# A change to a kernel

A Trainium2 kernel in Tile. Each change is traced through the code before it is run; then its result is given, and at the end why.

## The inputs

From the reference program:

~~~python
D_MODEL = 1024
BATCH = 1
SEQ = 256
DEPTH = 2
CTX_LEN = 256
GRID_W = 64
ATTN_HEADS = 8
ATTN_KV_HEADS = 2
HEAD_DIM = 64
WINDOW = 128
WBLOCK = 128
ROPE_THETA = 10000.0
HG_HEADS = 4
HG_DK = 128
HG_DV = 128
HG_CHUNK = 64
N_EXPERTS = 16
EXPERT_FF = 1024
CAPACITY_FACTOR = 2
N_MOD = 6
LN_EPS = 1e-6
DEEPNORM_ALPHA = (2 * DEPTH) ** 0.25
DEEPNORM_BETA = (8 * DEPTH) ** -0.25
ATTN_Q_DIM = ATTN_HEADS * HEAD_DIM
ATTN_KV_DIM = ATTN_KV_HEADS * HEAD_DIM
HG_K_DIM = HG_HEADS * HG_DK
HG_V_DIM = HG_HEADS * HG_DV
IN_SIZES = (ATTN_Q_DIM, ATTN_KV_DIM, ATTN_KV_DIM, HG_K_DIM, HG_K_DIM, HG_K_DIM, HG_V_DIM, HG_V_DIM, D_MODEL, D_MODEL)
IN_DIM = sum(IN_SIZES)
kernel_name = 'hybrid_swa_hgrn2_ecmoe_diffusion_block'
_drawn_inputs = setup_inputs
def setup_inputs(seed: int = 0) -> dict:
    key = jax.random.key(seed)
    ks = jax.random.split(key, 24)
    f32 = jnp.float32
    def nrm(k, shape, scale):
        return jax.random.normal(k, shape, f32) * scale
    D = D_MODEL
    return {
        'x': nrm(ks[0], (BATCH, SEQ, D), 1.0),
        'c': nrm(ks[1], (BATCH, D), 1.0),
        'ctx': nrm(ks[2], (BATCH, CTX_LEN, D), 1.0),
        'c_ctx': nrm(ks[3], (D,), 1.0),
        'w_mod': nrm(ks[4], (DEPTH, D, N_MOD * D), D ** -0.5),
        'b_mod': nrm(ks[5], (DEPTH, N_MOD * D), 0.02),
        'w_in': nrm(ks[6], (DEPTH, D, IN_DIM), D ** -0.5),
        'attn_sink': nrm(ks[7], (DEPTH, ATTN_HEADS), 1.0),
        'hgrn_lb_fw': nrm(ks[8], (DEPTH, HG_K_DIM), 0.5),
        'hgrn_lb_bw': nrm(ks[9], (DEPTH, HG_K_DIM), 0.5),
        'hgrn_norm_g': 1.0 + nrm(ks[10], (DEPTH, HG_V_DIM), 0.02),
        'w_branch_attn': nrm(ks[11], (DEPTH, ATTN_Q_DIM, D), DEEPNORM_BETA * ATTN_Q_DIM ** -0.5),
        'w_branch_hgrn': nrm(ks[12], (DEPTH, HG_V_DIM, D), DEEPNORM_BETA * HG_V_DIM ** -0.5),
        'w_out': nrm(ks[13], (DEPTH, D, D), DEEPNORM_BETA * D ** -0.5),
        'w_router': nrm(ks[14], (DEPTH, D, N_EXPERTS), D ** -0.5),
        'w_gate': nrm(ks[15], (DEPTH, N_EXPERTS, D, EXPERT_FF), D ** -0.5),
        'w_up': nrm(ks[16], (DEPTH, N_EXPERTS, D, EXPERT_FF), D ** -0.5),
        'w_down': nrm(ks[17], (DEPTH, N_EXPERTS, EXPERT_FF, D), DEEPNORM_BETA * EXPERT_FF ** -0.5),
        'ln_g': 1.0 + nrm(ks[18], (DEPTH, 2, D), 0.02),
        'ln_b': nrm(ks[19], (DEPTH, 2, D), 0.02),
    }
def setup_inputs(seed=0):
    import zlib
    import numpy as np
    out = dict(_drawn_inputs(seed))
    spreads = {}
    factors = {'ctx': 10.899,
     'b_mod': 4.84,
     'attn_sink': 48.417,
     'hgrn_lb_fw': 22.03,
     'hgrn_lb_bw': 8.0,
     'hgrn_norm_g': 34.956}
    for name, (base, spread) in spreads.items():
        noise = np.random.default_rng([zlib.crc32(name.encode()), seed]).standard_normal(out[name].shape)
        drawn = base * np.exp(spread * noise) if base else spread * noise
        out[name] = jnp.asarray(drawn.astype(out[name].dtype))
    for name, factor in factors.items():
        out[name] = (out[name] * factor).astype(out[name].dtype)
    return out
~~~

## The kernel

This version passes the check below. Parts that the changes do not touch are left out, as marked.

~~~python
import itertools
import math
from contextlib import ExitStack
import numpy as np
import concourse.bass as bass
import concourse.tile as tile
from concourse import mybir
from concourse._compat import with_exitstack
F32 = mybir.dt.float32
F32R = mybir.dt.float32r
I32 = mybir.dt.int32
AF = mybir.ActivationFunctionType
ALU = mybir.AluOpType
AX = mybir.AxisListType
PSUM = bass.MemoryType.PSUM
D = 1024
KT = D // 128
DEPTH = 2
HEADS = 8
DH = 64
NE = 16
CAP = 32
FF = 1024
HH = 4
IN_DIM = 5376
EPS = 1e-6
ALPHA = (2 * DEPTH) ** 0.25
O_QA, O_KA, O_VA, O_QH, O_ZF, O_ZB, O_IH, O_GH, O_GA, O_GB = (
    0, 512, 640, 768, 1280, 1792, 2304, 2816, 3328, 4352)
C_ID, C_ROT, C_COS, C_SIN, C_WM, C_TRI, C_ONE, C_IOTA, C_SEL, C_SUM, C_END = (
    0, 128, 256, 512, 768, 1024, 1152, 1280, 1312, 1408, 1424)
NEG = -1.0e30
PRI = 100
CH = 150
SPOTS = 24
LATE = (8, 8)
WMP = 12
AHEAD = (2, 7)
EARLY = ((7,),(7,))
# ... lines 40 to 75 left out
def _dram(t, offset, pattern):
    return bass.AP(tensor=t.tensor, offset=t.offset + offset, ap=pattern)
def _view(t, offset, pattern):
    return bass.AP(tensor=t.tensor, offset=t.offset + offset, ap=[list(t.ap[0])] + pattern)
class HL:
    def __init__(self, hi, lo):
        self.hi, self.lo = hi, lo
    def __getitem__(self, k):
        return HL(self.hi[k], self.lo[k])
@with_exitstack
def tile_kernel(ctx, tc, x, c, ctx_in, c_ctx, w_mod, b_mod, w_in, attn_sink, lb_fw, lb_bw, norm_g,
                w_br_a, w_br_h, w_out, w_router, w_gate, w_up, w_down, ln_g, ln_b, cst_d, msk_d, out):
    nc = tc.nc
    mm = nc.tensor.matmul
    def pool(stack, name, bufs=1, **kw):
        return stack.enter_context(tc.tile_pool(name=name, bufs=bufs, reuse_waits="tile", **kw))
    P = pool(ctx, "P")
    T = pool(ctx, "T")
    PS = ctx.enter_context(tc.tile_pool(name="PS", bufs=1, space=PSUM))
    def ps(tag, bufs):
        return PS.tile([128, 512], F32, name=tag, tag=tag, bufs=bufs)
    def acc():
        return ps("acc", 2)
    def tr():
        return ps("tr", 1)
    def hsb():
        return ps("hs", 1)
    def ob():
        return ps("o", 1)
    def mdb():
        return ps("md", 1)
    turn = [0]
    def tr3():
        turn[0] += 1
        return (tr, hsb, mdb)[turn[0] % 3]()
    def scb():
        return ps("sc", 2)
    def t2(name, tag="t2", bufs=2):
        return T.tile([128, 512], F32, name=name, tag=tag, bufs=bufs)
    def te(name):
        return t2(name, "te", 2)
    def tp(name):
        return t2(name, "tp", 1)
    def in_order(chain, ins):
        if chain:
            tc.add_manual_dep(ins.ins, chain[0].ins.name,
                              mybir.DependencyInfo(mybir.DependencyClass.NoSync, mybir.DependencyReason.DATA),
                              reason="order")
        chain[:] = [ins]
    def mm3(p, a, b, start, stop, **kw):
        mm(p, a.hi, b.hi, start=start, stop=False, **kw)
        mm(p, a.hi, b.lo, start=False, stop=False, **kw)
        mm(p, a.lo, b.hi, start=False, stop=stop, **kw)
# ... lines 129 to 132 left out
    cst = P.tile([128, C_END], F32, name="cst")
    in_order(first, nc.sync.dma_start(cst[:, :128], cst_d[:, :128]))
    ident = cst[:, C_ID:C_ID + 128]
    nhalf = P.tile([128, 8], F32, name="nhalf")
    nc.gpsimd.memset(nhalf, -0.5)
    neg = P.tile([128, 1], F32, name="neg")
    nc.gpsimd.memset(neg, -1.0)
    pt = tr()
    nc.tensor.transpose(pt[:, :16], crow, ident[:16, :16])
    ccol = P.tile([128, 16], F32, name="ccol")
    nc.vector.tensor_copy(ccol, pt[:, :16])
    scol = P.tile([128, KT, 32], F32, name="scol")
    nc.gpsimd.memset(scol, 0.0)
    sg = P.tile([128, 16], F32, name="sg")
# ... lines 147 to 149 left out
    msk = P.tile([128, 6, 32], I32, name="msk")
    nc.gpsimd.dma_start(msk.rearrange("p b c -> p (b c)"), msk_d)
    sink = P.tile([128, DEPTH, HEADS], F32, name="sink")
# ... lines 153 to 156 left out
    pt = ob()
    nc.tensor.transpose(pt[:, :24], rows, ident[:24, :24])
    cols = P.tile([128, 24], F32, name="cols")
    nc.vector.tensor_copy(cols, pt[:, :24])
    ng = cols[:, 16:24]
    lbc = P.tile([128, 2, HH], F32, name="lbc")
    olb = P.tile([128, 2, HH], F32, name="olb")
    lt = P.tile([128, 4, 2, HH], F32, name="lt")
# ... lines 165 to 176 left out
    MT = {l: P.tile([128, 12, 4, 2], F32, name=f"modT{l}") for l in range(DEPTH)}
    BM = P.tile([128, DEPTH, 12, 4], F32, name="bmod")
    brow = t2("brow")[:96, :128]
    nc.gpsimd.dma_start(brow, _dram(b_mod, 0, [[128, 96], [1, 128]]))
    pt = ob()
    nc.tensor.transpose(pt[:, :96], brow, ident[:96, :96])
    nc.vector.tensor_copy(BM.rearrange("p l q m -> p (l q m)"), pt[:, :96])
    for sec in (1, 4):
        v = BM[:, :, 2 * sec:2 * sec + 2]
        nc.vector.tensor_scalar(v, v, 1.0, None, op0=ALU.add)
    def mod_cols(l, pm, a, q0, dq, ns):
        nc.vector.tensor_copy(a, pm[:, 0:256])
        pt = mdb()
        for m in range(2):
            nc.tensor.transpose(pt[:, 128 * m:128 * m + 128], a[:, 128 * m:128 * m + 128], ident)
        pv = pt[:, 0:256].rearrange("p (m q j r) -> p q j m r", m=2, q=2, j=2)
        for s in range(ns):
            for q in range(2):
                nc.vector.tensor_tensor(MT[l][:, q0 + dq * q, :, s].rearrange("p (j m) -> p j m", j=2), pv[:, q, :, :, s],
                                        BM[:, l, q0 + dq * q].rearrange("p (j m) -> p j m", j=2), op=ALU.add)
    def mod_first(M0, g):
        pm = mdb()
        for k in range(KT):
            w = M0.tile([128, 1024], F32, name="wmod", bufs=8)
            in_order(first, nc.sync.dma_start(w.rearrange("p (a n) -> p a n", a=2),
                                              _dram(w_mod, k * 128 * 6 * D + 512 * g, [[6 * D, 128], [D, 2], [1, 512]])))
            for j in range(4):
                mm(pm[32 * j:32 * j + 32, 0:256], scol[:, k, :], w[:, 256 * j:256 * j + 256],
                   start=(k == 0), stop=(k == KT - 1))
        mod_cols(0, pm, t2("row")[:, 0:256], g, 2, 2)
    def mod_steps(l, q0, ns):
        state = {}
        def load(k, md):
            w = md.tile([128, 1024], F32, name="wmod", tag="wmod", bufs=2)
            ins = nc.sync.dma_start(w, _dram(w_mod, l * D * 6 * D + k * 128 * 6 * D + 512 * q0, [[6 * D, 128], [1, 1024]]))
            if first:
                in_order(first[:], ins)
            state[k] = w
        def work(k, md):
            if k == 0:
                state["p"] = mdb()
            pm, w = state["p"], state.pop(k)
            for j in range(4):
                mm(pm[32 * j:32 * j + 32, 0:256], scol[:, k, :], w[:, 256 * j:256 * j + 256],
                   start=(k == 0), stop=(k == KT - 1))
            if k < KT - 1:
                return
            mod_cols(l, pm, md.tile([128, 256], F32, name="mrow", tag="mrow", bufs=1), q0, 1, ns)
        return [(lambda md, k=k: load(k, md), lambda md, k=k: work(k, md)) for k in range(KT)]
    def mcol(l, sec, k, s):
        return MT[l][:, 2 * sec + k // 4, k % 4, s:s + 1]
    def bcast_rows(l, sec, dst, S, after=()):
        for s in range(S):
            for h in range(2):
                p = tr3()
                for m in range(4):
                    ins = nc.tensor.transpose(p[:, 128 * m:128 * m + 128],
                                              MT[l][:, 2 * sec + h, m, s:s + 1].to_broadcast([128, 128]), ident)
                    if after:
                        in_order(list(after), ins)
                nc.scalar.copy(dst[:, s, 512 * h:512 * h + 512], p)
    pows = []
    def ln_stats(src, n):
        st = T.tile([128, 2, 6], F32, name="st", tag="st" + n, bufs=2)
        mv = T.tile([128, 3], F32, name="mv", tag="mv" + n, bufs=3)
        for h in range(2):
            nc.vector.bn_stats(st[:, h], src[:, 512 * h:512 * h + 512])
        nc.vector.bn_aggr(mv[:, 0:2], st)
        nc.vector.tensor_scalar(mv[:, 2:3], mv[:, 1:2], EPS, None, op0=ALU.add)
        pows.append(nc.gpsimd.tensor_tensor(mv[:, 2:3], mv[:, 2:3], nhalf[:, 0:1], op=ALU.pow))
        return mv[:, 0:1], mv[:, 2:3]
    def ln_plain(dst, src, act=False):
        mu, r = ln_stats(src, "p")
        if act:
            m = T.tile([128, 1], F32, name="mr", tag="mr", bufs=2)
            nc.gpsimd.tensor_tensor(m, mu, r, op=ALU.mult)
            pows.append(nc.gpsimd.tensor_tensor(m, m, neg, op=ALU.mult))
            nc.scalar.activation(dst, src, AF.Identity, bias=m, scale=r)
        else:
            nc.vector.tensor_scalar(dst, src, mu, r, op0=ALU.subtract, op1=ALU.mult)
    def ln_params(l, i, dst, after=None):
        for d, src in zip(dst, (ln_g, ln_b)):
            if after:
                in_order(after, nc.sync.dma_start(d, _dram(src, (2 * l + i) * D, [[0, 128], [1, D]])))
            else:
                nc.gpsimd.dma_start(d, _dram(src, (2 * l + i) * D, [[0, 128], [1, D]]))
    def ln_affine(dst, src, lnp, share=False):
        mu, r = ln_stats(src, "a")
        nc.vector.scalar_tensor_tensor(dst, src, mu, lnp[0], op0=ALU.subtract, op1=ALU.mult)
        if share:
            nc.scalar.mul(dst, dst, r)
            nc.gpsimd.tensor_add(dst, dst, lnp[1])
        else:
            nc.vector.scalar_tensor_tensor(dst, dst, r, lnp[1], op0=ALU.mult, op1=ALU.add)
    def transposed(xh, s, k, sink_fn, p):
        for j in range(2):
            for i in range(2):
                nc.tensor.transpose(p[:, 256 * j + 128 * i:256 * j + 128 * i + 128],
                                    xh(2 * s + i)[:, 128 * (k + j):128 * (k + j) + 128], ident)
        for j in range(2):
            sink_fn(k + j, p[:, 256 * j:256 * j + 256], j)
    def modulate(eng, o, i, l, sec_sh, sec_sc, k, s):
        if eng:
            nc.vector.tensor_scalar(o, i, mcol(l, sec_sc, k, s), mcol(l, sec_sh, k, s), op0=ALU.mult, op1=ALU.add)
        else:
            nc.scalar.activation(o, i, AF.Identity, bias=mcol(l, sec_sh, k, s), scale=mcol(l, sec_sc, k, s))
    def to_uT(l, uT, xh, streams, banks=None, ks=range(0, KT, 2)):
        for k in ks:
            for s in streams:
                u = te("u")
                def sink_fn(kk, p, j):
                    modulate(j, u[:, 256 * j:256 * j + 256], p, l, 0, 1, kk, s)
                transposed(xh, s, k, sink_fn, banks[(k // 2 + 2 * s) % 4]() if banks else (tr, hsb, scb, scb, ob, acc)[(k + s) % 6]())
                d = uT[:, k:k + 2, 256 * s:256 * s + 256]
                uv = u.rearrange("p (a b) -> p a b", a=2)
                nc.scalar.copy(d.hi, uv)
                sub = nc.vector.tensor_sub(d.lo, uv, d.hi)
        return sub
    XX = []
    ready = []
    sX, sZ = ExitStack(), ExitStack()
    def new_X():
        for i, v in enumerate((x, ctx_in)):
            XP = pool(sX if i else ctx, f"X{i}", side="right")
            xt = XP.tile([128, 2, D], F32, name=f"X{i}")
            nc.gpsimd.dma_start(xt, _dram(v, 0, [[D, 128], [128 * D, 2], [1, D]]))
            XX.extend(xt[:, j, :] for j in range(2))
        return XX
    def xh_first(s0):
        L = pool(s0, "L0")
        xh0 = L.tile([128, 4, D], F32, name="xh0")
        for t in range(4):
            xi = L.tile([128, D], F32, name="xi", bufs=4)
            nc.scalar.dma_start(xi, (x if t < 2 else ctx_in)[0, 128 * (t % 2):128 * (t % 2) + 128, :])
            ln_plain(xh0[:, t, :], xi)
        return lambda t: xh0[:, t, :]
    def front(l, fillers, X=None, finish=None):
        last = l == DEPTH - 1
        S = 1 if last else 2
        NT = 2 * S
        TQ = 128 * NT
        wbase = l * D * IN_DIM
        st = ExitStack()
        HLp = pool(st, f"HL{l}")
        RW = pool(st, f"RW{l}")
        WM = pool(st, f"WM{l}")
        sU, sC = ExitStack(), ExitStack()
        def raw(name):
            return RW.tile([128, 2048], F32, name=name, tag="raw", bufs=3 if last else 2)
        todo = [0, 0]
        ahead = AHEAD[l]
        late = fillers[len(fillers) - LATE[l]:]
        fillers = fillers[:len(fillers) - LATE[l]]
        nfill = len(fillers)
        behind = []
        def filler(f):
            if f:
                f[0](WM)
                behind.append(f[1])
            if len(behind) > 0 or not f and behind:
                behind.pop(0)(WM)
        def fill():
            todo[0] += 1
            while fillers and todo[1] * SPOTS < (todo[0] - 2) * nfill:
                filler(fillers.pop(0))
                todo[1] += 1
        H = pool(st, f"H{l}")
        U = pool(sU, f"U{l}")
        attnT = H.tile([128, 4, TQ], F32, name="attnT", tag="attnT")
        hgT = H.tile([128, 4, TQ], F32, name="hgT")
        qT = H.tile([128, 4, TQ], F32, name="qT", tag="qT")
        uT = HL(*(U.tile([128, KT, 512], F32R, name="uT" + n) for n in "hl"))
        def split(w, k, Z=None, busy=None):
            n = w.shape[1]
            hi = (Z or HLp).tile([128, 2048], F32R, name="wh", tag="wh", bufs=2)[:, :n]
            lo = (Z or HLp).tile([128, 2048], F32R, name="wl", tag="wl", bufs=2)[:, :n]
            for i, eng in enumerate((nc.gpsimd if busy else nc.vector, nc.gpsimd)):
                r = slice(n // 2 * i, n // 2 * i + n // 2)
                nc.scalar.copy(hi[:, r], w[:, r])
                ins = eng.tensor_sub(lo[:, r], w[:, r], hi[:, r])
                if busy:
                    in_order([busy], ins)
            return HL(*(v.rearrange("p (k n) -> p k n", k=k) for v in (hi, lo)))
        def cols_tile(*segs, busy=None):
            fill()
            w = raw("win")
            wv = w.rearrange("p (k n) -> p k n", k=KT)
            o = 0
            for off, n in segs:
                ins = nc.sync.dma_start(wv[:, :, o:o + n], _dram(w_in, wbase + off, [[IN_DIM, 128], [128 * IN_DIM, KT], [1, n]]))
                in_order(first[:], ins)
                o += n
            return split(w, KT, None, busy)
        def fm(w, j, n, p=None):
            p = acc() if p is None else p
            for k in range(KT):
                mm3(p[:, :n], w[:, k, 128 * j:128 * j + 128], uT[:, k, 0:n], k == 0, k == KT - 1)
            return p
        def hg_q(h, w, j):
            p = fm(w, j, TQ)
            q = C.tile([128, TQ], F32, name="qraw", bufs=2)
            sgt = t2("sgt")
            nc.scalar.activation(sgt[:, :TQ], p[:, :TQ], AF.Sigmoid)
            nc.vector.tensor_mul(q, p[:, :TQ], sgt[:, :TQ])
            return q
        def hg_z(h, d, w, j, K, F):
            p = fm(w, j, 512)
            nc.scalar.activation(F[:, d], p, AF.Sigmoid)
            nc.scalar.activation(K[:, d], p, AF.Sigmoid, scale=-1.0)
            if l > 0:
                dd = 1 - d
                nc.vector.tensor_scalar(F[:, d], F[:, d], olb[:, dd, h:h + 1], lbc[:, dd, h:h + 1],
                                        op0=ALU.mult, op1=ALU.add)
                nc.vector.tensor_scalar(K[:, d], K[:, d], olb[:, dd, h:h + 1], None, op0=ALU.mult)
        def hg_chain(h, q, K, F):
            Q = C.tile([128, 2, TQ], F32, name="Q")
            Dg = C.tile([128, NT, 32], F32, name="Dg")
            AT = C.tile([128, NT, 128], F32, name="AT", bufs=2)
            A1 = C.tile([128, S, 2, 128], F32, name="A1")
            A2 = C.tile([128, 2, 256], F32, name="A2")
            def mask(i):
                return msk[:, i, None, :].to_broadcast([128, NT, 32])
            def sums(Pr, sel, p, start, stop):
                pr = Pr.rearrange("p (t b u) -> p b t u", b=4, u=32)
                for b in range(4):
                    mm(p[32 * b:32 * b + 32, 0:32 * NT].rearrange("p (t u) -> p t u", u=32),
                       cst[:, C_SEL + 32 * sel:C_SEL + 32 * sel + 32], pr[:, b], start=start, stop=stop)
            def take(i, p):
                pv = p[:, :32 * NT].rearrange("p (t u) -> p t u", u=32)
                if i == 0:
                    nc.vector.tensor_tensor(Dg, pv, mask(0), op=ALU.mult)
                else:
                    nc.vector.copy_predicated(Dg, mask(i), pv)
# ... lines 410 to 417 left out
            def update(m):
                f, nf = Fm[0], 512 // m
                if m < 128:
# ... lines 421 to 425 left out
                    fn = C.tile([128, 2, nf // 2], F32, name=f"F{2 * m}")
# ... lines 427 to 447 left out
            for i, m in ((3, 4), (4, 8), (5, 16)):
                KM = tp("KM")[:, :TQ]
# ... lines 450 to 502 left out
        def hg_out(h, A, ihv):
# ... lines 504 to 514 left out
            hg = C.tile([128, TQ], F32, name="hg")
            nc.scalar.activation(hg, p[:, :TQ], AF.Square)
            r = T.tile([128, 4], F32, name="hr", tag="hr", bufs=2)[:, :NT]
# ... lines 518 to 524 left out
            nc.vector.scalar_tensor_tensor(hgT[:, h, :], p[:, :TQ], ng[:, 4 * l + h:4 * l + h + 1], hgT[:, h, :],
                                           op0=ALU.mult, op1=ALU.mult)
        def rope(dst, praw):
            qr = t2("qr")
            nc.scalar.copy(qr[:, 0:256], praw)
            p = tr()
            mm(p[:, :256], cst[:, C_ROT:C_ROT + 128], qr[:, 0:256], start=True, stop=True)
            nc.vector.tensor_tensor(qr[:, 256:512], p[:, :256], cst[:, C_SIN:C_SIN + 256], op=ALU.mult)
            nc.gpsimd.tensor_mul(qr[:, 0:256], qr[:, 0:256], cst[:, C_COS:C_COS + 256])
            nc.vector.tensor_add(dst, qr[:, 0:256], qr[:, 256:512])
        def attention(s, i2, qT, kT, va):
# ... lines 536 to 540 left out
            for g in range(2):
                eT = C.tile([128, 4, 4, 128], F32, name="eT")
                for i in range(4):
# ... lines 544 to 551 left out
                    v4 = T.tile([128, 6], F32, name="v4", tag="v4", bufs=4)
# ... lines 553 to 574 left out
        def chains():
            nonlocal C, kT, va, ihv
            C = pool(sC, f"C{l}")
            kT = C.tile([128, 4, 512], F32, name="kT")
            va = C.tile([128, 4, 128], F32, name="va")
            ihv = C.tile([128, 4, 512], F32, name="ihv")
        def blk_gate(h, w, j):
            p = fm(w, j, TQ)
            nc.scalar.activation(hgT[:, h, :], p[:, :TQ], AF.Sigmoid)
            nc.vector.tensor_mul(hgT[:, h, :], hgT[:, h, :], p[:, :TQ])
        def blk_ka(w, j):
            p = fm(w, j, 512)
            kr = t2("kr")
            rope(kr[:, 0:256], p[:, 0:256])
            nc.scalar.copy(kr[:, 256:512], p[:, 256:512])
            for g in range(2):
                for h in range(2):
                    (nc.scalar.copy if h else nc.vector.tensor_copy)(kT[64 * h:64 * h + 64, 2 * g + h, :],
                                                                     kr[64 * g:64 * g + 64, :])
        def blk_va(w, j):
            p = fm(w, j, 512)
            vr = t2("vr")
            nc.scalar.copy(vr, p)
            pt = tr()
            for t in range(4):
                nc.tensor.transpose(pt[:, 128 * t:128 * t + 128], vr[:, 128 * t:128 * t + 128], ident)
            nc.vector.tensor_copy(va.rearrange("p a b -> p (a b)"), pt)
        def blk_qa(i, w, j):
            p = fm(w, j, TQ)
            rope(qT[:, i, 0:256], p[:, 0:256])
            if S == 2:
                nc.scalar.copy(qT[:, i, 256:512], p[:, 256:512])
        def blk_ih(j, w):
            for t in range(4):
                p = acc()
                for k in range(KT):
                    mm3(p[:, :256], uT[:, k, 128 * t:128 * t + 128], w[:, k, :], k == 0, k == KT - 1)
                nc.scalar.copy(ihv[:, t, 256 * j:256 * j + 256], p[:, :256])
        def head_in(h):
            K = C.tile([128, 2, 512], F32, name="K", bufs=2)
            F = C.tile([128, 2, 512], F32, name="F", bufs=2)
# ... lines 616 to 622 left out
            with tc.high_priority(offset=CH):
                A = hg_chain(h, q, K, F)
            blk_gate(h, w, 1)
            return A
        def kv_in():
            nc.gpsimd.memset(kT[64:128, 0:4:2, :], 0.0)
            nc.gpsimd.memset(kT[0:64, 1:4:2, :], 0.0)
            w = cols_tile((O_KA, 256))
            blk_ka(w, 0)
            blk_va(w, 1)
        def q_in(i):
            w = cols_tile((O_QA + 256 * i, 256), busy=marks[i] if marks else None)
            for j in range(2):
                blk_qa(2 * i + j, w, j)
        def ih_in(i):
            blk_ih(i, cols_tile((O_IH + 256 * i, 256)))
# ... lines 639 to 656 left out
        def gate(b, n2):
            w = cols_tile(((O_GA, O_GB)[b] + 128 * n2, 256))
            for j in range(2):
                p = fm(w, j, TQ)
                v = H.tile([128, TQ], F32, name="sgs", tag="sgs", bufs=2 * ahead)
                nc.scalar.activation(v, p[:, :TQ], AF.Sigmoid)
                sgs[b, n2 + j] = v
        order = [(b, n2) for n2 in range(0, KT, 2) for b in range(2)]
        pending = list(order)
        def next_gate():
            gate(*pending.pop(0))
        att = lambda s, i: attention(s, i, qT, kT, va) if s < S else None
        A = {}
# ... lines 670 to 719 left out
        X = X or new_X()
        TG = TQ // 2
        yin = {}
        for g in (1, 0):
            Y = pool(sR, f"Y{g}{l}", side="right")
            yin[g] = HL(*(Y.tile([128, KT, TG], F32R, name="yin" + n) for n in "hl"))
        sG = ExitStack()
        G = pool(sG, f"G{l}", side="right")
        ah = []
        for b, src in enumerate((attnT, hgT)):
            v = HL(G.tile([128, 4, TQ], F32R, name=f"ah{b}h"),
                   H.tile([128, 4, TQ], F32R, name=f"ah{b}l", tag=("qT", "attnT")[b]))
# ... lines 732 to 736 left out
        def branch(b, n2):
# ... lines 738 to 742 left out
            for j in range(2):
                p = acc()
                for i in range(4):
                    mm3(p[:, :TQ], w[:, i, 128 * j:128 * j + 128], ah[b][:, i, :], i == 0, i == 3)
                y = te("y")[:, :TQ] if b else t2("y")[:, :TQ]
                nc.vector.tensor_mul(y, sgs[b, n2 + j], p[:, :TQ])
                if b == 0:
                    ys[j] = y
                else:
                    nc.gpsimd.tensor_add(y, ys[j], y)
                    for g in range(2):
                        yg, d = y[:, TG * g:TG * g + TG], yin[g][:, n2 + j, :]
                        nc.scalar.copy(d.hi, yg)
                        nc.vector.tensor_sub(d.lo, yg, d.hi)
        wo = {}
        def out_w(h, kh):
            w = raw("wo")
            nc.sync.dma_start(w.rearrange("p (k n) -> p k n", k=4),
                              _dram(w_out, l * D * D + 512 * kh * D + 512 * h, [[D, 128], [128 * D, 4], [1, 512]]))
            wo[h, kh] = split(w, 4, None if h else WO)
        for i, bn in enumerate(order):
            if 0 < i <= len(order) - ahead:
                next_gate()
                if i == len(order) - ahead:
                    sU.close()
                    WO = pool(st, f"WO{l}")
# ... lines 769 to 772 left out
        for h in range(2):
            for kh in range(2):
                if (h, kh) not in wo:
                    out_w(h, kh)
        while fillers or behind:
            filler(fillers.pop(0) if fillers else None)
        g1b = raw("g1b").rearrange("p (s n) -> p s n", s=2)
        bcast_rows(l, 2, g1b, S)
        lnp = raw("lnp").rearrange("p (s n) -> p s n", s=2)
        lnp = (lnp[:, 0, :], lnp[:, 1, :])
        ln_params(l, 0, lnp)
        for t, h in ((0, 0), (1, 0), (0, 1), (1, 1), (2, 0), (3, 0), (2, 1), (3, 1)) if S == 2 else ((0, 0), (0, 1), (1, 0), (1, 1)):
            p = acc()
            hs = slice(512 * h, 512 * h + 512)
            g, o = divmod(128 * t, TG)
            for k in range(KT):
                mm3(p, yin[g][:, k, o:o + 128], wo[h, k // 4][:, k % 4, :], k == 0, k == KT - 1)
            nc.vector.tensor_mul(p, p, g1b[:, t // 2, hs])
            nc.vector.scalar_tensor_tensor(X[t][:, hs], X[t][:, hs], ALPHA, p, op0=ALU.mult, op1=ALU.add)
            if h:
                ln_affine(X[t], X[t], lnp)
        while late or behind:
            filler(late.pop(0) if late else None)
        return X, sR, st
    def moe(l, X, M, slots):
        last = l == DEPTH - 1
        S = 1 if last else 2
        NT = 2 * S
        loads = []
        def eload(src, e):
            ts = []
            for h in range(4):
                w = next(slots)()
                w = w.rearrange("p (k n) -> p k n", k=2)
                in_order(loads, nc.sync.dma_start(w, _dram(src, (l * NE + e) * D * FF + 256 * h * FF, [[FF, 128], [128 * FF, 2], [1, FF]])))
                ts.append(w)
            return ts
        def wrow(ts, k):
            return ts[k // 2][:, k % 2]
        xh, xs = M["xh"], M["xs"]
        wr = tp("wr").rearrange("p (s k e) -> p s k e", s=2, k=KT)
        wraw = t2("wraw")[:, :KT * 32].rearrange("p (k e) -> p k e", e=32)
        nc.gpsimd.memset(wraw, 0.0)
        nc.gpsimd.dma_start(wraw[:, :, 0:NE], _dram(w_router, l * D * NE, [[NE, 128], [128 * NE, KT], [1, NE]]))
        pl = tr()
        bcol = T.tile([128, 2], F32, name="bcol", tag="bcol")
        for s in range(S):
            for h in range(2):
                nc.gpsimd.tensor_tensor(wr[:, s, 4 * h:4 * h + 4], wraw[:, 4 * h:4 * h + 4],
                                        MT[l][:, 8 + h, :, s, None].to_broadcast([128, 4, 32]), op=ALU.mult)
            for k in range(KT):
                j = k % 4
                mm(pl[32 * j:32 * j + 32, s:s + 1], wraw[:, k], MT[l][:, 6 + k // 4, j, s:s + 1], start=(k == j), stop=(k > j))
        nc.vector.tensor_copy(bcol[:, 0:S], pl[:, 0:S])
        iota = cst[:, None, None, C_IOTA:C_IOTA + CAP].to_broadcast([128, 2, 4, CAP])
        def route(s):
            pb = hsb if s else tr
            pl = pb()
            aff = T.tile([128, 2, NE], F32, name="aff", tag="aff", bufs=2)
            wk = t2("wk")[:NE, :]
            afT, wk = wk[:, 0:256], wk[:, 256:512]
            for i in range(2):
                t = 2 * s + i
                ln_plain(xh[:, t, :], X[t], i == 0)
                for h in range(2):
                    p = scb()
                    for m in range(4):
                        nc.tensor.transpose(p[:, 128 * m:128 * m + 128], xh[:, t, 512 * h + 128 * m:512 * h + 128 * m + 128], ident)
                    u = te("u2")
                    (nc.vector.tensor_copy if h else nc.scalar.copy)(u, p)
                    for m in range(4):
                        mm(pl[32 * m:32 * m + 32, 128 * i:128 * i + 128], wr[:, s, 4 * h + m], u[:, 128 * m:128 * m + 128],
                           start=(h == 0), stop=(h == 1))
                lT = te("lT")[:, :128]
                nc.vector.tensor_scalar(lT, pl[:, 128 * i:128 * i + 128], bcol[:, s:s + 1], None, op0=ALU.add)
                o = pl[:, 256 + NE * i:256 + NE * i + NE]
                mm(o, lT, cst[:, C_SUM:C_SUM + NE], start=True, stop=True)
                r4 = T.tile([128, 4], F32, name="r4", tag="r4", bufs=2)
                nc.vector.tensor_reduce(r4[:, 0:1], o, axis=AX.X, op=ALU.max, negate=True)
                nc.scalar.activation(aff[:, i], o, AF.Exp, bias=r4[:, 0:1], accum_out=r4[:, 1:2])
                nc.vector.reciprocal(r4[:, 2:3], r4[:, 1:2])
                nc.vector.tensor_scalar(aff[:, i], aff[:, i], r4[:, 2:3], None, op0=ALU.mult)
                pt = ob()
                nc.tensor.transpose(pt[:NE, :128], aff[:, i, :], ident)
                nc.vector.tensor_copy(afT[:, 128 * i:128 * i + 128], pt[:NE, :128])
            mx = T.tile([NE, 8], F32, name="mx", tag="mx", bufs=2)
            cur = afT
            for _ in range(CAP // 8):
                nc.vector.max(mx, cur)
                nc.vector.match_replace(wk, mx, cur, -1.0)
# ... lines 863 to 865 left out
            nc.vector.tensor_mul(wk, wk, afT)
            pt = pb()
            for i in range(2):
                nc.tensor.transpose(pt[:, NE * i:NE * i + NE], wk[:, 128 * i:128 * i + 128], ident[:NE, :NE])
            mk = T.tile([128, 2, NE], F32, name="mk", tag="mk", bufs=2)
            return aff, mk, pt[:, :2 * NE].rearrange("p (i e) -> p i e", i=2)
        OHs = {}
        def onehot(gi, s):
            if s == 0:
                OHs[gi % 2] = late["OH"] if gi % 2 else OH
            mk = rt[s][1 if gi else 2]
            nc.vector.tensor_tensor(OHs[gi % 2][:, 2 * s:2 * s + 2], iota,
                                    mk[:, :, 4 * gi:4 * gi + 4, None].to_broadcast([128, 2, 4, CAP]), op=ALU.is_equal)
            if gi == 0:
                nc.vector.tensor_copy(*rt[s][1:])
        def weights(gi, s):
            OW = t2("OW")[:, :256].rearrange("p (i e c) -> p i e c", i=2, c=CAP)
            nc.gpsimd.tensor_tensor(OW, OHs[gi % 2][:, 2 * s:2 * s + 2],
                                    rt[s][0][:, :, 4 * gi:4 * gi + 4, None].to_broadcast([128, 2, 4, CAP]), op=ALU.mult)
            pt = tr3()
            for i in range(2):
                nc.tensor.transpose(pt[:, 128 * i:128 * i + 128], OW[:, i].rearrange("p e c -> p (e c)"), ident)
            nc.vector.tensor_copy(M["oT"][:, s, :], pt[:, :256])
        def gather(gi, s, after=()):
            for k4 in range(0, KT, 4):
                p = tr3() if gi else (ob, acc)[k4 // 4]()
                for k in range(k4, k4 + 4):
                    for i in range(2):
                        t = 2 * s + i
                        ins = mm(p[:, 128 * (k - k4):128 * (k - k4) + 128], xh[:, t, 128 * k:128 * k + 128],
                                 OHs[gi % 2][:, t].rearrange("p e c -> p (e c)"), start=(i == 0), stop=(i == 1))
                        if after:
                            in_order(list(after), ins)
                for k in range(k4, k4 + 4):
                    modulate(k % 2, xs[:, k, :, 32 * s:32 * s + 32],
                             p[:, 128 * (k - k4):128 * (k - k4) + 128].rearrange("p (e c) -> p e c", c=CAP), l, 3, 4, k, s)
        rt = []
        for s in range(S):
            with tc.high_priority(offset=PRI):
                rt.append(route(s))
        OH = tp("OH")[:, :256 * S].rearrange("p (t e c) -> p t e c", e=4, c=CAP)
        for s in range(S):
            onehot(0, s)
            gather(0, s)
        def combine(gi, s):
            for t in range(2 * s, 2 * s + 2):
                for hh in range(2):
                    hs = slice(512 * hh, 512 * hh + 512)
                    p = tr3() if gi < 3 or s == 0 else (scb, hsb)[hh]()
                    mm(p, M["oT"][:, s, 128 * (t % 2):128 * (t % 2) + 128], Y[:, s, hs], start=True, stop=True)
                    if gi == 0:
                        ins = nc.vector.scalar_tensor_tensor(X[t][:, hs], X[t][:, hs], ALPHA, p, op0=ALU.mult, op1=ALU.add)
                    else:
                        ins = nc.vector.tensor_add(X[t][:, hs], X[t][:, hs], p)
                    if ready:
                        in_order(list(ready), ins)
        G = 2 if S == 2 else 4
        MW = 128 // G
        NW = FF // G
        NB = NW // 128
        for gi in range(4):
            for e4 in range(4):
                e = 4 * gi + e4
                wg = eload(w_gate, e)
                wu = eload(w_up, e)
                wd = eload(w_down, e)
                pg, pu = acc(), acc()
                for w, p in ((wg, pg), (wu, pu)):
                    for k in range(KT):
                        for j in range(G):
                            ins = mm(p[MW * j:MW * j + MW, :NW], xs[:, k, e4, :], wrow(w, k)[:, NW * j:NW * j + NW],
                                     start=(k == 0), stop=(k == KT - 1))
                    if e == 0 and w is wg:
                        begun = [ins]
                if e4 == 3 and gi < 3:
                    for s in range(S):
                        onehot(gi + 1, s)
                        gather(gi + 1, s, begun)
                h = t2("h")[:, :NW]
                nc.scalar.activation(h, pg[:, :NW], AF.Silu)
                nc.vector.tensor_mul(h, h, pu[:, :NW])
                pt = scb()
                for m in range(NB):
                    nc.tensor.transpose(pt[:, 128 * m:128 * m + 128], h[:, 128 * m:128 * m + 128], ident)
                hT = t2("hT")[:, :NW]
                nc.scalar.copy(hT, pt[:, :NW])
                py = ob()
                for kt in range(KT):
                    j, m = kt // NB, kt % NB
                    for dj in range(G):
                        mm(py[MW * dj:MW * dj + MW, :NW], hT[:, 128 * m + MW * j:128 * m + MW * j + MW],
                           wrow(wd, kt)[:, NW * dj:NW * dj + NW], start=(kt == 0), stop=(kt == KT - 1))
                if e == 0:
                    late = M["late"]()
                    Y, g2 = late["Y"], late["g2"]
                    p = tr3()
                    for dj in range(G):
                        for s in range(S):
                            r = MW * dj + 32 * s
                            for m in range(NB):
                                q = NB * dj + m
                                ins = mm(p[r:r + 32, 128 * m:128 * m + 128], MT[l][:, 10 + q // 4, q % 4, s:s + 1].to_broadcast([128, 32]),
                                         ident, start=True, stop=True, skip_group_check=True)
                                in_order(list(begun), ins)
                    nc.scalar.copy(g2, p[:, :NW])
                if e4 == 1:
                    for s in range(S):
                        weights(gi, s)
                for dj in range(G):
                    for s in range(S):
                        r = MW * dj + 32 * s
                        o = Y[32 * e4:32 * e4 + 32, s, NW * dj:NW * dj + NW]
                        nc.vector.tensor_tensor(o, py[r:r + 32, :NW], g2[r:r + 32], op=ALU.mult)
            if gi < 3:
                for s in range(S):
                    combine(gi, s)
        lnp = M["lnp"]()
        ln_params(l, 1, lnp, loads)
        def finish(s):
            combine(3, s)
            for t in range(2 * s, 2 * s + 2):
                ln_affine(X[t], X[t], lnp)
        return finish
    fillers = []
    for q0 in (4, 6, 8, 10):
        fillers += mod_steps(0, q0, 2)
    for q0 in (0, 2):
        fillers += mod_steps(1, q0, 2)
    X, sR, st = front(0, fillers)
    sR.close()
    st.close()
    def moe_pools(l, st, S, zones, right=()):
        M, slots, once = {}, [], []
        shapes = {"xh": [2 * S, D], "OH": [2 * S, 4, CAP], "xs": [KT, 4, 32 * S], "oT": [S, 256], "pad": [1280]}
        rest = {"g2": [256 * S], "OH": [2 * S, 4, CAP], "Y": [S, D]}
        parts = []
        for z, names in enumerate((right,) + zones if right else zones):
            Z = pool(sZ, f"ZR{l}", side="right") if names is right else pool(st, f"Z{l}{z}")
            for n in names:
                if isinstance(n, int):
                    for i in range(n):
                        w = 2304 if z == 2 + (right != ()) else 2048
                        slots.append(lambda Z=Z, i=i, w=w: Z.tile([128, w], F32, name=f"w{i}", tag=f"w{i}")[:, :2048])
                elif n not in shapes:
                    once.append(lambda Z=Z, n=n: Z.tile([128, 2048], F32, name="w" + n, tag=n))
                    parts.append((n, lambda Z=Z, n=n: Z.tile([128, 2048], F32, name=n, tag=n)))
                else:
                    M[n] = Z.tile([128] + shapes[n], F32, name=n, tag=n)
                    if n == ("xh" if l else "xs"):
                        M["lnp"] = lambda Z=Z, n=n: (lambda v: (v[:, 0], v[:, 1]))(Z.tile([128, 2, D], F32, name="lnp", tag=n))
        def late():
            got = {}
            for names, new in parts:
                t, o = new(), 0
                for n in names.split():
                    w = math.prod(rest[n])
                    got[n] = t[:, o:o + w]
                    if len(rest[n]) == 2:
                        got[n] = got[n].rearrange("p (a b) -> p a b", a=rest[n][0])
                    elif len(rest[n]) == 3:
                        got[n] = got[n].rearrange("p (a b c) -> p a b c", a=rest[n][0], b=rest[n][1])
                    o += w
            return got
        M["late"] = late
        return M, slots, once
    with ExitStack() as st:
        M, s, once = moe_pools(0, st, 2, ([4], [2], [1], [3], ["g2 OH", 3], ["xh", 3]), ("Y", "xs", "oT"))
        a, b, c = s[7:10] + s[13:16], s[10:13], s[0:6]
        d = a + b[:2] + c[2:6] + b[2:] + c[:2]
        finish = moe(0, XX, M, itertools.chain(a, once[1:], b, once[:1], c,
                                               itertools.cycle(d[:WMP] + s[6:7] + d[WMP:])))
    X, sR, st = front(1, sum((mod_steps(1, q0, 1) for q0 in (4, 6, 8, 10)), []), XX, finish)
    sR.close()
    st.close()
    with ExitStack() as st:
        M, s, once = moe_pools(1, st, 1, ([4], [3], [1], ["xh", "xs", "oT", "pad", 1], [4], [4], [1], [1], ["Y g2 OH"]))
        moe(1, XX, M, itertools.cycle(s[13:17] + s[7:9] + s[17:19] + s[9:13] + s[0:7]))(0)
    for t in range(2):
        nc.sync.dma_start(out[0, 128 * t:128 * t + 128, :], XX[t])
_INS = ['x', 'c', 'ctx', 'c_ctx', 'w_mod', 'b_mod', 'w_in', 'attn_sink', 'hgrn_lb_fw', 'hgrn_lb_bw',
        'hgrn_norm_g', 'w_branch_attn', 'w_branch_hgrn', 'w_out', 'w_router', 'w_gate', 'w_up', 'w_down',
        'ln_g', 'ln_b']
_OUTS = [((1, 256, 1024), 'float32')]
def kernel(**inputs):
    import numpy as _np
    import concourse.bacc as _bacc
    import concourse.tile as _tile
    from concourse import mybir as _mybir
    from concourse.bass_utils import run_bass_kernel_spmd as _run
    nc = _bacc.Bacc("TRN2", target_bir_lowering=False, num_devices=1)
    arrays, args = {}, []
    named = [(n, _np.ascontiguousarray(inputs[n])) for n in _INS]
    cst, msk = _shape_tables()
    named += [("cst", cst), ("msk", msk)]
    for name, a in named:
        arrays[f"in_{name}_dram"] = a
        args.append(nc.dram_tensor(f"in_{name}_dram", a.shape, _mybir.dt.from_np(a.dtype), kind="ExternalInput").ap())
    for i, (shape, dtype) in enumerate(_OUTS):
        dt = _mybir.dt.from_np(_np.dtype(dtype))
        args.append(nc.dram_tensor(f"out_{i}_dram", shape, dt, kind="ExternalOutput").ap())
    with _tile.TileContext(nc, schedule_with_timeline_sim=True) as tc:
        tile_kernel(tc, *args)
    r = _run(nc, [arrays], core_ids=[0])
# ... lines 1069 to 1071 left out
~~~

## The check

Each version is built for the chip and then run in the instruction-level simulator with its race detector on. The run must end, and the outputs must be finite and agree with the reference within bounds. A version can fail by a data race, a semaphore race, a deadlock, NaN or inf, wrong values, a read of memory that it has not written, or a refusal by the build. The simulator fills memory that was never written with NaN and refuses most reads of bytes that still belong to an earlier tile. Tile gives a tile its slot at its first write; tiles of one tag take their slots in the order in which the code first writes them, while other ready work may be reordered; a deadlock over slots is found when the kernel is built.

## Change 1, to the kernel above

~~~diff
--- before.py
+++ after.py
@@ -240,7 +240,7 @@
         st = T.tile([128, 2, 6], F32, name="st", tag="st" + n, bufs=2)
         mv = T.tile([128, 3], F32, name="mv", tag="mv" + n, bufs=3)
         for h in range(2):
-            nc.vector.bn_stats(st[:, h], src[:, 512 * h:512 * h + 512])
+            nc.vector.bn_stats(st[:, h], src[h] if isinstance(src, list) else src[:, 512 * h:512 * h + 512])
         nc.vector.bn_aggr(mv[:, 0:2], st)
         nc.vector.tensor_scalar(mv[:, 2:3], mv[:, 1:2], EPS, None, op0=ALU.add)
         pows.append(nc.gpsimd.tensor_tensor(mv[:, 2:3], mv[:, 2:3], nhalf[:, 0:1], op=ALU.pow))
@@ -262,7 +262,12 @@
                 nc.gpsimd.dma_start(d, _dram(src, (2 * l + i) * D, [[0, 128], [1, D]]))
     def ln_affine(dst, src, lnp, share=False):
         mu, r = ln_stats(src, "a")
-        nc.vector.scalar_tensor_tensor(dst, src, mu, lnp[0], op0=ALU.subtract, op1=ALU.mult)
+        if isinstance(src, list):
+            for h in range(2):
+                hs = slice(512 * h, 512 * h + 512)
+                nc.vector.scalar_tensor_tensor(dst[:, hs], src[h], mu, lnp[0][:, hs], op0=ALU.subtract, op1=ALU.mult)
+        else:
+            nc.vector.scalar_tensor_tensor(dst, src, mu, lnp[0], op0=ALU.subtract, op1=ALU.mult)
         if share:
             nc.scalar.mul(dst, dst, r)
             nc.gpsimd.tensor_add(dst, dst, lnp[1])
@@ -810,7 +815,7 @@
         def wrow(ts, k):
             return ts[k // 2][:, k % 2]
         xh, xs = M["xh"], M["xs"]
-        wr = tp("wr").rearrange("p (s k e) -> p s k e", s=2, k=KT)
+        wr = M["oT"].rearrange("p s (k e) -> p s k e", k=KT)
         wraw = t2("wraw")[:, :KT * 32].rearrange("p (k e) -> p k e", e=32)
         nc.gpsimd.memset(wraw, 0.0)
         nc.gpsimd.dma_start(wraw[:, :, 0:NE], _dram(w_router, l * D * NE, [[NE, 128], [128 * NE, KT], [1, NE]]))
@@ -843,7 +848,7 @@
                     for m in range(4):
                         mm(pl[32 * m:32 * m + 32, 128 * i:128 * i + 128], wr[:, s, 4 * h + m], u[:, 128 * m:128 * m + 128],
                            start=(h == 0), stop=(h == 1))
-                lT = te("lT")[:, :128]
+                lT = tp("lT")[:, :128]
                 nc.vector.tensor_scalar(lT, pl[:, 128 * i:128 * i + 128], bcol[:, s:s + 1], None, op0=ALU.add)
                 o = pl[:, 256 + NE * i:256 + NE * i + NE]
                 mm(o, lT, cst[:, C_SUM:C_SUM + NE], start=True, stop=True)
@@ -886,6 +891,15 @@
             for i in range(2):
                 nc.tensor.transpose(pt[:, 128 * i:128 * i + 128], OW[:, i].rearrange("p e c -> p (e c)"), ident)
             nc.vector.tensor_copy(M["oT"][:, s, :], pt[:, :256])
+            if gi == 3 and s == 0:
+                O4 = t2("O4").rearrange("p (i j c) -> p i j c", i=2, c=CAP)[:, :, 0:4]
+                pt = tr3()
+                for i in range(2):
+                    nc.gpsimd.tensor_copy(O4[:, i], OW[:, i, 3:4].to_broadcast([128, 4, CAP]))
+                    nc.tensor.transpose(pt[:, 128 * i:128 * i + 128], O4[:, i].rearrange("p j c -> p (j c)"), ident)
+                o4 = te("o4")[:, :256]
+                nc.vector.tensor_copy(o4, pt[:, :256])
+                end.append(o4)
         def gather(gi, s, after=()):
             for k4 in range(0, KT, 4):
                 p = tr3() if gi else (ob, acc)[k4 // 4]()
@@ -919,6 +933,32 @@
                         ins = nc.vector.tensor_add(X[t][:, hs], X[t][:, hs], p)
                     if ready:
                         in_order(list(ready), ins)
+        end = []
+        def end_begin():
+            for t in range(2):
+                for hh in range(2):
+                    hs = slice(512 * hh, 512 * hh + 512)
+                    p = (tr, hsb, mdb, scb)[2 * t + hh]()
+                    mm(p, ident, X[t][:, hs], start=True, stop=False, skip_group_check=True)
+                    mm(p, M["oT"][:96, 0, 128 * t:128 * t + 128], Y[:96, 0, hs], start=False, stop=False, skip_group_check=True)
+                    end.append(p)
+        def end_last(py):
+            Yl = t2("Yl")[:, :NW]
+            nc.vector.tensor_tensor(Yl, py[:, :NW], g2, op=ALU.mult)
+            done = {}
+            for i in range(G // 2):
+                for t in range(2):
+                    for hh in range(2):
+                        dj = G // 2 * hh + (i + t) % (G // 2)
+                        r, o = MW * dj, NW * dj % 512
+                        b = 2 * t + hh
+                        ins = mm(end[1 + b][:, o:o + NW], end[0][r:r + 32, 128 * t:128 * t + 128], Yl[r:r + 32],
+                                 start=False, stop=True, skip_group_check=True)
+                        if b in done:
+                            tc.add_manual_dep(ins.ins, done[b].ins.name,
+                                              mybir.DependencyInfo(mybir.DependencyClass.Sync, mybir.DependencyReason.DATA),
+                                              reason="bank")
+                        done[b] = ins
         G = 2 if S == 2 else 4
         MW = 128 // G
         NW = FF // G
@@ -941,6 +981,8 @@
                     for s in range(S):
                         onehot(gi + 1, s)
                         gather(gi + 1, s, begun)
+                if e == 15:
+                    end_begin()
                 h = t2("h")[:, :NW]
                 nc.scalar.activation(h, pg[:, :NW], AF.Silu)
                 nc.vector.tensor_mul(h, h, pu[:, :NW])
@@ -971,8 +1013,10 @@
                 if e4 == 1:
                     for s in range(S):
                         weights(gi, s)
+                if e == 15:
+                    end_last(py)
                 for dj in range(G):
-                    for s in range(S):
+                    for s in range(e == 15, S):
                         r = MW * dj + 32 * s
                         o = Y[32 * e4:32 * e4 + 32, s, NW * dj:NW * dj + NW]
                         nc.vector.tensor_tensor(o, py[r:r + 32, :NW], g2[r:r + 32], op=ALU.mult)
@@ -982,9 +1026,10 @@
         lnp = M["lnp"]()
         ln_params(l, 1, lnp, loads)
         def finish(s):
-            combine(3, s)
+            if s:
+                combine(3, s)
             for t in range(2 * s, 2 * s + 2):
-                ln_affine(X[t], X[t], lnp)
+                ln_affine(X[t], X[t] if s else end[1 + 2 * t:3 + 2 * t], lnp)
         return finish
     fillers = []
     for q0 in (4, 6, 8, 10):
@@ -1031,7 +1076,7 @@
     with ExitStack() as st:
         M, s, once = moe_pools(0, st, 2, ([4], [2], [1], [3], ["g2 OH", 3], ["xh", 3]), ("Y", "xs", "oT"))
         a, b, c = s[7:10] + s[13:16], s[10:13], s[0:6]
-        d = a + b[:2] + c[2:6] + b[2:] + c[:2]
+        d = a + b[:1] + c[1:6] + b[1:] + c[:1]
         finish = moe(0, XX, M, itertools.chain(a, once[1:], b, once[:1], c,
                                                itertools.cycle(d[:WMP] + s[6:7] + d[WMP:])))
     X, sR, st = front(1, sum((mod_steps(1, q0, 1) for q0 in (4, 6, 8, 10)), []), XX, finish)
~~~

### Trace

1. The diff in order.
 - `ln_stats`, `ln_affine`: the source may be a list of two [128,512] tiles.
 - `wr`: moves from tag `tp` to `M["oT"]`. `lT`: moves from tag `te` to `tp`.
 - `weights`: for group 3, stream 0 it also builds `O4` (tag `t2`), a second `tr3()` bank, and `o4` (tag `te`), appended to `end`.
 - `end_begin` and `end_last`: four PSUM banks (`tr`, `hs`, `md`, one `sc`) take X, experts 12 to 14, then expert 15. A manual `Sync` edge is added.
 - Expert loop: calls at `e == 15`; the Y write skips stream 0 there.
 - `finish(0)`: drops `combine(3, 0)` and normalises from the banks.
 - Layer 0 `d`: weight slots permuted.

2. `wr` in `oT`. In layer 0 `oT` is [128, 2, 256]; `"p s (k e) -> p s k e"` with k=8 gives e=32, the former shape. In layer 1 it is [128, 1, 8, 32], and only s=0 is indexed. Who writes before the read? The `nc.gpsimd.tensor_tensor(wr[:, s, 4 * h:4 * h + 4], ...)` calls with h=0,1 fill all eight k before `route(s)`. Does `weights(0, s)` overwrite it too soon? It runs at e=1, after both routes in code, and it is the same tile, so Tile tracks the write after the reads. The old layer 0 `wr` had 512 columns and the new one also has 512.

3. `lT` on `tp`, one slot. In layer 0's `moe` the order of first writes is lT(0,0), lT(0,1), lT(1,0), lT(1,1), then `OH = tp("OH")`. Each lT is last read by its own `mm(o, lT, ...)`, before the next one is written. OH comes after `rt.append(route(s))` for every s, and nothing in the printed moe code writes `tp` afterwards. Had `wr` stayed on `tp`, lT would have waited on a tile read by later routes; `wr` has moved, so no cycle arises.

4. `O4` and `o4`. At e=13 the `t2` sequence is h, hT, OW(0), O4, OW(1). O4 takes hT's slot, whose last readers are the `py` matmuls, earlier in code. OW(0) is still live while O4 is filled, but it is in the other slot. `t2("O4")` has 512 = 2·8·32 columns, so j=8 and `0:4` leaves [128,2,4,32]; `OW[:, i, 3:4]` is [128,1,32] broadcast to 4. All operands are SBUF, which is legal on GpSimd. All 128 transposed columns per i are written. After the transpose, row 32j+c holds the weights of expert 15 at slot c for every j, and columns are tokens. The two `tr3()` calls take consecutive banks of three.
 Does `te` get reused before `end_last` reads `o4`? The moe users of `te` besides `o4` are u2 in `route` only, earlier in code, so no later moe tile asks for a `te` slot while `o4` is held until e=15.

5. `end` order. `weights(3,0)` at e=13 appends o4 as `end[0]`; `end_begin` at e=15 appends banks 1 to 4 in the order (t,hh) = 00, 01, 10, 11. `finish` takes `end[1 + 2 * t:3 + 2 * t]`: t=0 gives 1,2 and t=1 gives 3,4. Each layer has its own list, since `end = []` is inside `moe`.

6. `end_begin` contents. X already has ALPHA (gi=0) and groups 0 to 2, since combine(2,0) follows e=11. `oT` was rewritten at e=13 with group 3. Rows 0:96 of Y come from e=12, 13, 14, all earlier in code. A 96-row contraction from partition 0 is legal: the `brow` transpose already uses one. The first matmul has `start=True` across all 512 columns; the Trainium skill's PSUM page says that clears the bank's written bits and overwrites, so later `start=False` matmuls add.

7. `end_last`, layer 0: G=2, MW=64, NW=512, so i=0, dj=hh, r=64·hh, o=0. Row r of py holds stream 0 (r = 64·dj + 32·0), and g2 has the same row layout with 512 columns. The lhsT and rhs both start at r. Each bank gets one 32-row matmul.
 Layer 1: G=4, MW=32, NW=256. For i=0: bank 0 r=0 o=0; bank 1 r=64 o=0; bank 2 r=32 o=256; bank 3 r=96 o=256. For i=1: bank 0 r=32 o=256; bank 1 r=96 o=256; bank 2 r=0 o=0; bank 3 r=64 o=0. Both halves of every bank are covered, with dj·256 matching the output column block.
 Yl takes h's `t2` slot; h was last read by the transposes. It is one PSUM and one SBUF input on VectorE.

8. Two row tiles in one bank. The skill warns that TensorE writes from different row tiles may not hit one PSUM bank together, and queue order does not prevent it. Bank 0 in layer 1 gets r=0 then r=32. Is anything between them? `tc.add_manual_dep(..., DependencyClass.Sync ...)` on `done[b]` makes the second wait on the first. In layer 0 `done` is never hit, which is right for one matmul per bank. Could the 96-row matmul run beside r=96? Rows 64 and below share its row groups. For r=96, the matmul also needs Yl, which needs VectorE after the whole `py` chain of expert 15; `end_begin` is earlier in code, and its inputs exist before that chain. Whether 96 rows leave the fourth row group free is not stated; a small doubt remains.

9. PSUM banks held. From e=15 until `finish(0)`, tr, hs, md and one of two sc are live. In between: `pt = scb()` takes the second sc; `py` takes o; pg and pu take acc. No `tr3()` is called at e=15, because gi=3 does no gather and `weights` ran at e=13. Then `combine(3, 1)` in `finish(1)` uses scb and hsb. If `finish(1)` or a filler's `mdb()` preceded `finish(0)`, `hs` or `md` would be claimed early. The call site in `front` is among the left-out lines. A filler needs the third `fill()` (`todo[0] - 2` positive), and layer 1 projections need u from X, which needs `finish`. Nothing printed puts a PSUM user ahead.

10. Left-zone closing. Layer 0's `st` closes before `finish`; g2 and xh live there, but `end_last` used g2 inside `moe`. `finish` touches PSUM, X, and lnp, oT, Y in the right-hand zone. Vector writes `dst = X[t]` after the identity matmuls read it, a tracked order. `range(e == 15, S)` is range(1,2) or range(1,1): stream 0's rows 96:128 of Y stay stale, and their only reader, `combine(3, 0)`, is gone.

11. Slots. b has 3 and c 6: new d is s7,8,9,13,14,15,10,1,2,3,4,5,11,12,0, 15 distinct entries as before. The prefix has 17 loads, so s1 returns at load 24, and its first tile was load 12, consumed in e=1. Loads for e=1 precede load 24, so the wait resolves.

12. `ln_affine` list path. `bn_stats` and `scalar_tensor_tensor` each take one PSUM tensor of 512 columns; lnp is sliced by `hs`. Both halves are normalised with joint statistics, and X in SBUF is fully written.

13. Weighing. No fault is certain. The riskiest access is the pair of differently placed row tiles in one bank in layer 1, closed by the `Sync` edge on `done[b]`; next is holding three single-slot banks into unseen `front` lines. The forecast is a pass.

Verdict before the run: it passes the check (chance of passing: 80 in 100).

### Result

The version failed with a data race.

~~~text
PsumBankConflict: PSUM bank conflict (core 0): PE WRITE(tr_12371) and the earlier PE WRITE(tr_12371) both use PSUM bank 0, partitions 0-31, and nothing orders them: the earlier instruction is PE instruction #7248 and engine PE is only synchronized with PE instructions through #7247. PSUM collision: two Tensor Engine matmuls from different row tiles (stationary operands at SBUF partitions 0 and 32, tiling mode 32x128) write the same PSUM bank quadrant (partitions 0-127 and 0-127) without ordering. The PE array runs different row tiles of one tiling mode concurrently; on trn2 this is NRT error 1004 (PSUM_COLLISION) at 4 or more fp32 columns per matmul and silently wrong sums at 1-2 columns.
Prior Instruction I-12426 :  PE Matmult wait:S[DVE_49]>=1383 out=[dt.float32@tr_12371_set:[[512, 128], [1, 256]]] in=[dt.float32@Yl_12424_set:[[512, 32], [1, 256]], dt.float32@o4_12140_set:[[512, 32], [1, 128]]] start_tensor_calc=False stop_tensor_calc=True tile_size=(32, 128) tile_position=(0, 0) 
Current Instruction I-12430 :  PE Matmult out=[dt.float32@tr_12371_set+256:[[512, 128], [1, 256]]] in=[dt.float32@Yl_12424_set+16384:[[512, 32], [1, 256]], dt.float32@o4_12140_set+16384:[[512, 32], [1, 128]]] start_tensor_calc=False stop_tensor_calc=True tile_size=(32, 128) tile_position=(32, 0)  update:S[PE_49]+=5
~~~

## Trying a fix

The message names bank 0, tile `tr_12371`: I-12426 (PE #7248, row tile at partition 0, columns 0 to 255) and I-12430 (row tile at 32, columns 256 to 511), with PE synchronised only through #7247. I-12430 prints no wait. These are bank `b = 0` in layer 1's `end_last`: `i = 0` gives `dj = 0`, `r = 0`, `o = 0`; `i = 1` gives `dj = 1`, `r = 32`, `o = 256`. Step 8 trusted the manual `Sync` edge, but between two TensorE instructions it left queue order only. The change's line `r, o = MW * dj, NW * dj % 512` set it off, and all four banks pair two row tiles. A repair must give each bank one row tile. Packing both column blocks of `Yl` onto the same 32 partitions does that and drops the useless edge.

~~~diff
--- before.py
+++ after.py
@@ -944,20 +944,13 @@
                     end.append(p)
         def end_last(py):
-            Yl = t2("Yl")[:, :NW]
-            nc.vector.tensor_tensor(Yl, py[:, :NW], g2, op=ALU.mult)
-            done = {}
-            for i in range(G // 2):
-                for t in range(2):
-                    for hh in range(2):
-                        dj = G // 2 * hh + (i + t) % (G // 2)
-                        r, o = MW * dj, NW * dj % 512
-                        b = 2 * t + hh
-                        ins = mm(end[1 + b][:, o:o + NW], end[0][r:r + 32, 128 * t:128 * t + 128], Yl[r:r + 32],
-                                 start=False, stop=True, skip_group_check=True)
-                        if b in done:
-                            tc.add_manual_dep(ins.ins, done[b].ins.name,
-                                              mybir.DependencyInfo(mybir.DependencyClass.Sync, mybir.DependencyReason.DATA),
-                                              reason="bank")
-                        done[b] = ins
+            Yl = t2("Yl")
+            for dj in range(G):
+                r, o, q = MW * dj, NW * dj % 512, 64 * (NW * dj // 512)
+                nc.vector.tensor_tensor(Yl[q:q + 32, o:o + NW], py[r:r + 32, :NW], g2[r:r + 32], op=ALU.mult)
+            for t in range(2):
+                for hh in range(2):
+                    q = 64 * hh
+                    mm(end[1 + 2 * t + hh], end[0][q:q + 32, 128 * t:128 * t + 128], Yl[q:q + 32],
+                       start=False, stop=True, skip_group_check=True)
         G = 2 if S == 2 else 4
         MW = 128 // G
~~~

Each bank now takes a single 32-row matmul of 512 columns, from partition 0 or 64, in both layers, as layer 0 already did. `o4` repeats its 32 rows in every quadrant, so the weights match. `Yl` keeps its `t2` slot, and only its written rows 0:32 and 64:96 are read. Moving a block between quadrants repeats what the Y writes do. The remaining risk is a value fault or a later conflict that the race hid, which seems small. Chance of passing: 88 in 100.

The patched version passed the check.

The pass bears out that one row tile per bank in `end_last` removes the reported conflict and that the outputs still agree; it was not run on a chip. The patch cures the fault. One row tile per bank was not the only possible repair, as the try's "must" had it: a real completion wait between the two matmuls would also order them. It gives up the single multiply into `Yl`, which becomes two in layer 0 and four in layer 1, and the interleaving of layer 1's 32-row tiles across banks. The printed lines show no other place to mend.

## Why change 1 failed

The Trainium skill's PSUM page has the deciding rule: different row tiles must not access one bank at the same time, and software must synchronize them. Before the change, `combine` put one matmul over all 128 partitions into each bank. A chip could be harmed: for such writes that overlap, the page measured error 1004 at 4 or more columns. Whether these overlap, with three matmuls between them, is not shown.

The trace in hindsight. Step 8 reached the exact pair, "Bank 0 in layer 1 gets r=0 then r=32", and closed it by saying that the manual `Sync` dependency "on `done[b]` makes the second wait on the first". That took the name of a dependency class for a semaphore wait. The edge needed proof and had none, and step 13 repeated the claim, calling the pair "closed by the `Sync` edge on `done[b]`".

Step 8's remaining doubt, the 96-row matmul beside r=96, is not what was reported. The message has PE synchronized through #7247, likely by way of the `DVE_49` wait for `Yl`. In layer 1 of the patched version the 32-row matmuls start at partitions 0 and 64 only, so none sits at r=96. Layer 0's reading was right: one matmul per bank in `end_last`. The slot count in step 11 recounts correctly.

To carry over. When matmuls of one tiling mode whose operands start at different SBUF row tiles write the same PSUM bank quadrant, look for a real completion wait or an explicit drain between them. A manual dependency between two TensorE instructions does not prove one, whereas keeping a bank's matmuls on one row tile, as the patch does with a single matmul per bank at that point, leaves no such pair to order.
